# A change to a kernel

A Trainium2 kernel in raw Bass for eight cores. Each change is traced through the code before it is run; then its result is given, and at the end why.

## The inputs

From the reference program:

~~~python
D_MODEL = 1024
BATCH = 16
SEQ = 2048
DEPTH = 1
NSA_HEADS = 8
NSA_KV_HEADS = 2
NSA_GROUP = NSA_HEADS // NSA_KV_HEADS
HEAD_DIM = 64
CMP_BLOCK = 32
CMP_STRIDE = 16
CMP_HIDDEN = 256
SEL_BLOCK = 64
SEL_TOPK = 8
WINDOW = 256
WIN_QBLOCK = 128
FORCE_SCORE = 1.0e4
RET_HEADS = 4
RET_QK_DIM = 64
RET_V_DIM = 128
RET_CHUNK = 128
D_FF = 4 * D_MODEL
ROPE_THETA = 10000.0
EPS = 1e-6
NEG_INF = -1.0e30
NSA_Q_DIM = NSA_HEADS * HEAD_DIM
NSA_KV_DIM = NSA_KV_HEADS * HEAD_DIM
NSA_GATE_DIM = 3 * NSA_HEADS
RET_QK_WIDTH = RET_HEADS * RET_QK_DIM
RET_V_WIDTH = RET_HEADS * RET_V_DIM
MIX_WIDTH = NSA_Q_DIM + RET_V_WIDTH
IN_SIZES = [NSA_Q_DIM, NSA_KV_DIM, NSA_KV_DIM, NSA_KV_DIM, NSA_KV_DIM, NSA_KV_DIM, NSA_KV_DIM,
            NSA_GATE_DIM, RET_QK_WIDTH, RET_QK_WIDTH, RET_V_WIDTH, RET_V_WIDTH]
IN_WIDTH = sum(IN_SIZES)
def setup_inputs(seed: int = 0) -> dict:
    key = jax.random.key(seed)
    ks = jax.random.split(key, 16)
    nrm = lambda k, shape, s: jax.random.normal(k, shape, jnp.float32) * s
    L = DEPTH
    return {
        "x": nrm(ks[0], (BATCH, SEQ, D_MODEL), 1.0),
        "ln1_w": 1.0 + nrm(ks[1], (L, D_MODEL), 0.02),
        "w_in": nrm(ks[2], (L, D_MODEL, IN_WIDTH), D_MODEL ** -0.5),
        "q_norm_w": 1.0 + nrm(ks[3], (L, HEAD_DIM), 0.02),
        "k_norm_w": 1.0 + nrm(ks[4], (L, 3, HEAD_DIM), 0.02),
        "cmp_pe_k": nrm(ks[5], (L, CMP_BLOCK, HEAD_DIM), 0.02),
        "cmp_pe_v": nrm(ks[6], (L, CMP_BLOCK, HEAD_DIM), 0.02),
        "cmp_wk1": nrm(ks[7], (L, CMP_BLOCK * HEAD_DIM, CMP_HIDDEN), (CMP_BLOCK * HEAD_DIM) ** -0.5),
        "cmp_wk2": nrm(ks[8], (L, CMP_HIDDEN, HEAD_DIM), CMP_HIDDEN ** -0.5),
        "cmp_wv1": nrm(ks[9], (L, CMP_BLOCK * HEAD_DIM, CMP_HIDDEN), (CMP_BLOCK * HEAD_DIM) ** -0.5),
        "cmp_wv2": nrm(ks[10], (L, CMP_HIDDEN, HEAD_DIM), CMP_HIDDEN ** -0.5),
        "ret_norm_w": 1.0 + nrm(ks[11], (L, RET_HEADS, RET_V_DIM), 0.02),
        "w_out": nrm(ks[12], (L, MIX_WIDTH, D_MODEL), MIX_WIDTH ** -0.5),
        "ln2_w": 1.0 + nrm(ks[13], (L, D_MODEL), 0.02),
        "w_up": nrm(ks[14], (L, D_MODEL, D_FF), D_MODEL ** -0.5),
        "w_down": nrm(ks[15], (L, D_FF, D_MODEL), D_FF ** -0.5),
    }
~~~

## The kernel

This version passes the check below. Parts that the changes do not touch are left out, as marked.

~~~python
from contextlib import ExitStack
import numpy as np
import concourse.bass as bass
import concourse.mybir as mybir
from concourse.bass_utils import run_bass_kernel_spmd
F32 = mybir.dt.float32
BF16 = mybir.dt.bfloat16
ALU = mybir.AluOpType
AF = mybir.ActivationFunctionType
NEG = -30000.0
S = 2048
D = 1024
CH = 512
NCH_FULL = S // CH
EPS = 1e-6
def _consts():
    c = {}
    c["c_ident"] = np.eye(128, dtype=np.float32)
    R = np.zeros((64, 64), np.float32)
    for m in range(32):
        R[m, m + 32] = -1.0
        R[m + 32, m] = 1.0
    rt = np.zeros((128, 128), np.float32)
# ... lines 24 to 44 left out
    E = np.zeros((32, S), np.float32)
# ... lines 46 to 59 left out
    bias = np.where(forced, 1.0e4, np.where(valid, 0.0, -1.0)).astype(np.float32)
    c["c_selbias"] = np.ascontiguousarray(bias.reshape(16, 128, 32).transpose(1, 0, 2))
    H = 4
# ... lines 63 to 77 left out
def build(NB=2, NCH=NCH_FULL, consts=None):
    nc = bass.Bass("TRN2", target_bir_lowering=False)
    gamma_c = consts["_gamma_c"]
    NT = NB * NCH
    def din(name, shape):
        return nc.dram_tensor(name, list(shape), F32, kind="ExternalInput").ap()
    x_d = din("x", [NB, S, D])
    w_in_d = din("w_in", [D, 2840])
# ... lines 86 to 92 left out
    lnw1_d = din("ln1_t", [128, 8])
    lnw2_d = din("ln2_t", [128, 8])
    qkw_d = din("qkw_t", [128, 4])
    pek_d = din("pek_t", [128, 16])
    pev_d = din("pev_t", [128, 16])
    retw_d = din("retw", [1, 512])
    cd = {k: din(k, v.shape) for k, v in consts.items() if not k.startswith("_")}
    out_d = nc.dram_tensor("out", [NB, S, D], F32, kind="ExternalOutput").ap()
    pe, act, dve, pool, sp = nc.tensor, nc.scalar, nc.vector, nc.gpsimd, nc.sync
    with ExitStack() as es:
        def sb(name, shape, dt=F32):
            return es.enter_context(nc.sbuf_tensor("sb_" + name, list(shape), dt))[:]
        ident = sb("ident", [128, 128], BF16)
        rt = sb("rt", [128, 128], BF16)
        onesb = sb("onesb", [128, 128], BF16)
        cos = sb("cos", [128, S], F32)
        sin = sb("sin", [128, S], F32)
        cmpmask = sb("cmpmask", [128, S], BF16)
# ... lines 111 to 117 left out
        lnw1 = sb("lnw1", [128, 8], F32)
        lnw2 = sb("lnw2", [128, 8], F32)
        qkw = sb("qkw", [128, 4], F32)
        pek = sb("pek", [128, 16], BF16)
        pev = sb("pev", [128, 16], BF16)
# ... lines 123 to 126 left out
        epsb = sb("epsb", [128, 1], F32)
        biasH = sb("biasH", [128, 4], F32)
# ... lines 129 to 139 left out
        xh = sb("xh", [128, 4, D], F32)
        tokb = sb("tokb", [128, 4, D], BF16)
        T8 = [sb(f"T8_{i}", [128, 8, CH], BF16) for i in range(2)]
        QT = sb("QT", [96, 8, CH], BF16)
# ... lines 144 to 150 left out
        ss = sb("ss", [128, 8 * NT], F32)
        rstd = sb("rstd", [128, 8 * NT], F32)
# ... lines 153 to 160 left out
        PT = [sb(f"PT{i}", [128, CH], BF16) for i in range(4)]
        HT = sb("HT", [128, 2, 64], BF16)
# ... lines 163 to 175 left out
        stv = sb("stv", [128, 4], F32)
        actT = [sb(f"actT{i}", [128, 4, CH], BF16) for i in range(2)]
        relu_t = sb("relu_t", [128, CH], F32)
        WS = [sb(f"WS{i}", [128, 4096], BF16) for i in range(4)]
        bank = [es.enter_context(nc.psum_tensor(f"pb{i}", [128, 512], F32))[:] for i in range(8)]
        bankh = [b.bitcast(BF16) for b in bank]
        names = ["const_in", "const_sw", "dve_init", "x_in", "xs_in", "x_out",
                 "pe_ln", "pe_proj", "pe_cmp", "pe_score", "pe_pv", "pe_ret", "pe_wout", "pe_up", "pe_down",
                 "act_ln", "act_proj", "act_cmp", "act_exp", "act_mask", "act_ret", "act_mix", "act_up",
                 "dve_ln", "dve_proj", "dve_cmp", "dve_branch", "dve_topk", "dve_ret", "dve_res",
                 "ws_in0", "ws_in1", "ws_in2", "ws_in3"]
        sems = {nm: es.enter_context(nc.semaphore(nm)) for nm in names}
        count = dict.fromkeys(names, 0)
        tok = {}
        def up(name, by=1):
            count[name] += by
            return sems[name], by
        def at(name):
            return sems[name], count[name]
        keys = ["CK0", "CV0"]
        for n in range(NT):
            keys += [(n, k) for k in ("S0", "S1", "S2", "S3", "S4", "S5", "CK", "CV", "O0", "O1")]
            for fc in range(8):
                keys += [(n, "U", fc), (n, "D", fc)]
        item = {k: i for i, k in enumerate(keys)}
        def wslot(key, pattern, **kw):
            return WS[item[key] % 4].rearrange(pattern, **kw)
        evac = [None] * 8
        turn = {"A": 0, "B": 0}
        def ring(which):
            turn[which] += 1
            return (turn[which] - 1) % 5 if which == "A" else 5 + (turn[which] - 1) % 3
        NTASK = 11
        KEY = ["S0"] * 4 + ["S1"] + ["S2"] * 2 + ["S3"] * 4
        COL = [0, 128, 256, 384, 0, 0, 256, 0, 128, 256, 384]
        WCOL = [0] * 4 + [1, 2, 3] + [None] * 4
        def rope_dst(n, i):
            t0 = (n % NCH) * CH
            if i < 4:
# ... lines 215 to 223 left out
            return (r[:, 2 * j, :], 0), (r[:, 2 * j + 1, :], 64)
        def attention_order(n):
            ci = n % NCH
            pieces = [("ret", n, s, p) for s in range(4) for p in range(9)][::-1]
# ... lines 228 to 256 left out
        def order():
            yield ("load",)
            yield ("init",)
            yield ("biasH", 0)
            yield ("wfree", "CK0")
            yield ("biasH", 1)
            yield ("wfree", "CV0")
            for n in range(NT):
                yield ("xload", n)
                yield ("tail", n)
                if n == 0:
                    for t in range(4):
                        yield ("ln", 0, "x", t)
                    for t in range(4):
                        yield ("T", 0, "x", t)
                for k in range(NTASK + 2):
                    yield ("proj", n, k)
                    if k == 4:
                        yield ("vc", n)
# ... lines 276 to 289 left out
                    yield ("rg", n, t)
                yield ("wfree", (n, "S5"))
                for kv in range(2):
                    yield ("cmp1", n, kv)
                    yield ("wfree", (n, "CK" if kv == 0 else "CV"))
                    yield ("cmp2", n, kv)
                yield ("cmp3", n)
# ... lines 297 to 329 left out
        def pe_program():
            for st in order():
                kind = st[0]
                if kind == "init":
                    pe.wait_ge(*tok["const", 0])
                    pe.wait_ge(*tok["const", 1])
                    pe.wait_ge(*tok["init"])
                elif kind == "biasH":
                    kv = st[1]
                    b = kv
                    pek_or_v = pev if kv else pek
                    w1 = wslot(keys[kv], "p (i m) -> p i m", i=16)
                    pe.wait_ge(*tok["w", keys[kv]])
                    for mh in range(2):
                        for i in range(16):
                            mm = pe.matmul(bank[kv][:, mh:mh + 1], w1[:, i, mh * 128:(mh + 1) * 128],
                                           pek_or_v[:, i:i + 1], start=i == 0, stop=i == 15, skip_group_check=True)
                    mm.then_inc(*up("pe_cmp"))
                    tok["bias", kv] = tok["wlast", keys[kv]] = at("pe_cmp")
                elif kind == "T":
                    _, n, what, t = st
                    for half in range(2):
                        b = ring("A")
                        pe.wait_ge(*tok["rows", n, what, t])
                        if what == "m":
                            pe.wait_ge(*tok["ret_out", n, t])
# ... lines 356 to 442 left out
                    mm.then_inc(*up("pe_proj"))
                    tok["rg", n, t] = b, at("pe_proj")
                    tok["wlast", (n, "S5")] = at("pe_proj")
                elif kind == "cmp1":
                    _, n, kv = st
                    key = (n, "CV" if kv else "CK")
                    src = vcw if kv else kcw
                    w1 = wslot(key, "p (i m) -> p i m", i=16)
                    pe.wait_ge(*tok["w", key])
                    pe.wait_ge(*tok["vc_rows" if kv else "kc_rows", n])
                    for mh in range(2):
                        b = ring("A")
                        pe.wait_ge(*evac[b])
                        for i in range(16):
                            mm = pe.matmul(bank[b][:, 0:64].rearrange("p (g c) -> p g c", g=2),
                                           w1[:, i, mh * 128:(mh + 1) * 128], src[:, :, 2 * i:2 * i + 512:16],
                                           start=i == 0, stop=i == 15, skip_group_check=True)
                        mm.then_inc(*up("pe_cmp"))
                        tok["hid", n, kv, mh] = b, at("pe_cmp")
                    tok["wlast", key] = at("pe_cmp")
                elif kind == "cmp2":
# ... lines 464 to 466 left out
                    for g in range(2):
                        b = ring("A")
                        pe.wait_ge(*evac[b])
                        for mh in range(2):
                            mm = pe.matmul(bank[b][0:64, 0:32], w2[:, mh, :], HT[:, mh, g * 32:(g + 1) * 32],
                                           start=mh == 0, stop=mh == 1, skip_group_check=True)
                        mm.then_inc(*up("pe_cmp"))
                        tok["kvcmp", n, kv, g] = b, at("pe_cmp")
                elif kind == "cmp3":
# ... lines 476 to 652 left out
        def act_program():
            slots = 0
            for st in order():
                kind = st[0]
                if kind == "init":
                    act.wait_ge(*tok["const", 0])
                    act.wait_ge(*tok["const", 1])
                    act.wait_ge(*tok["init"])
                elif kind == "ln":
                    _, n, what, t = st
                    col = 8 * n + (4 if what == "h" else 0) + t
# ... lines 664 to 666 left out
                    elif n > 0:
                        act.wait_ge(*tok["xs", n, t])
                    else:
                        act.wait_ge(*tok["x", n])
                    if ("rows_read", t) in tok:
                        act.wait_ge(*tok["rows_read", t])
                    act.activation(tokb[:, t, :], src, AF.Square,
                                   accum_out=ss[:, col:col + 1]).then_inc(*up("act_ln"))
                    act.wait_ge(*at("act_ln"))
                    act.activation(rstd[:, col:col + 1], ss[:, col:col + 1], AF.Sqrt, bias=epsb,
                                   scale=1.0 / D).then_inc(*up("act_ln"))
                    tok["sd", n, what, t] = at("act_ln")
                elif kind == "T" and st[2] == "m":
                    _, n, what, t = st
                    for half in range(2):
# ... lines 682 to 703 left out
                elif kind == "rope_norm":
                    _, n, j = st
                    if 0 <= j < NTASK and WCOL[j] is not None:
# ... lines 707 to 709 left out
                        if j >= 2 or n > 0:
                            act.wait_ge(*(tok["qn", n, j - 2] if j >= 2 else tok["qn", n - 1, 6]))
                        act.activation(rs, bank[b], AF.Ln, bias=epsb).then_inc(*up("act_proj"))
                        evac[b] = at("act_proj")
                        act.wait_ge(*at("act_proj"))
                        act.activation(rs, rs, AF.Exp, scale=-0.5).then_inc(*up("act_proj"))
                        tok["rs", n, j] = at("act_proj")
                    elif 0 <= j < NTASK:
# ... lines 718 to 740 left out
                    evac[b] = tok["rgs", n] = at("act_proj")
                elif kind == "cmp1":
                    _, n, kv = st
                    for mh in range(2):
                        b, ready = tok["hid", n, kv, mh]
                        act.wait_ge(*ready)
                        if n == 0 and kv == 0 and mh == 0:
                            act.wait_ge(*tok["biasH"])
                        act.activation(HT[:, mh, :], bank[b][:, 0:64], AF.Silu,
                                       bias=biasH[:, kv * 2 + mh:kv * 2 + mh + 1]).then_inc(*up("act_cmp"))
                        evac[b] = tok["hidT", n, kv] = at("act_cmp")
                elif kind in ("c_score", "w_score", "s_score"):
# ... lines 753 to 756 left out
                    if ("PT_read", slot) in tok:
                        act.wait_ge(*tok["PT_read", slot])
                    act.activation(PT[slot][:, lo:hi], bank[b][:, lo:hi], AF.Exp, scale=0.125).then_inc(*up("act_exp"))
                    evac[b] = tok["exp", st[1:], kind[0]] = at("act_exp")
                    tok["PT", st[1:], kind[0]] = slot, lo, hi
# ... lines 762 to 769 left out
                elif kind == "ret":
                    _, n, s, p = st
                    if p == 2:
# ... lines 773 to 779 left out
                        for hr in range(4):
                            a = act.activation(ysq[:, hr, :], bank[b][:, hr * 128:(hr + 1) * 128], AF.Square,
                                               accum_out=st1[:, n, s, 4 + hr:5 + hr])
                        a.then_inc(*up("act_ret"))
                        evac[b] = tok["stats", n, s] = at("act_ret")
                    elif p == 5:
                        act.wait_ge(*tok["var", n, s])
                        act.activation(stv, stv, AF.Sqrt, bias=epsb).then_inc(*up("act_ret"))
                        tok["ysd", n, s] = at("act_ret")
                        act.wait_ge(*tok["state", n, s])
                        act.activation(state_bf, state, AF.Copy).then_inc(*up("act_ret"))
                        tok["state_bf", n + (s == 3), (s + 1) % 4] = at("act_ret")
                    elif p == 7:
                        act.wait_ge(*tok["yscale", n, s])
                        act.wait_ge(*tok["stats", n, s])
                        for hr in range(4):
                            a = act.activation(ysb[s % 2][:, hr, :], ysb[s % 2][:, hr, :], AF.Identity,
                                               bias=st2[:, hr:hr + 1], scale=stv[:, hr:hr + 1])
                        a.then_inc(*up("act_ret"))
                        tok["ynorm", n, s] = at("act_ret")
                elif kind == "mix":
# ... lines 801 to 818 left out
        def dve_program():
            chains = 0
            for st in order():
                kind = st[0]
                if kind == "load":
# ... lines 824 to 830 left out
                    dve.memset(ss, 0.0)
                    dve.memset(st1, 0.0).then_inc(*up("dve_init"))
                    tok["init"] = at("dve_init")
                    evac[:] = [tok["init"]] * 8
                elif kind == "init":
                    dve.wait_ge(*tok["const", 0])
                    dve.wait_ge(*tok["const", 1])
                    dve.wait_ge(*tok["init"])
                elif kind == "biasH":
                    kv = st[1]
                    dve.wait_ge(*tok["bias", kv])
                    dve.tensor_copy(biasH[:, kv * 2:kv * 2 + 2], bank[kv][:, 0:2]).then_inc(*up("dve_cmp"))
                    evac[kv] = tok["biasH"] = at("dve_cmp")
                elif kind == "tail":
                    _, n = st
                    if n % NCH == 0:
# ... lines 847 to 859 left out
                elif kind == "ln":
                    _, n, what, t = st
                    col = 8 * n + (4 if what == "h" else 0) + t
                    src = xs if what == "x" and n > 0 else xh[:, t, :]
                    dve.wait_ge(*tok["sd", n, what, t])
                    dve.reciprocal(rstd[:, col:col + 1], rstd[:, col:col + 1]).then_inc(*up("dve_ln"))
                    dve.wait_ge(*at("dve_ln"))
                    dve.tensor_scalar(tokb[:, t, :], src, rstd[:, col:col + 1], None, ALU.mult).then_inc(*up("dve_ln"))
                    tok["rows", n, what, t] = at("dve_ln")
                elif kind == "T" and st[2] != "m":
                    _, n, what, t = st
                    lnw, dst = (lnw1, T8[0]) if what == "x" else (lnw2, T8[1])
                    for half in range(2):
                        b, ready = tok["T", n, what, t, half]
                        dve.wait_ge(*ready)
                        dve.tensor_tensor(dst[:, half * 4:(half + 1) * 4, t * 128:(t + 1) * 128],
                                          bankh[b][:, 0:512].rearrange("p (j q) -> p j q", j=4),
                                          lnw[:, half * 4:(half + 1) * 4].unsqueeze(2).broadcast_to([128, 4, 128]),
                                          ALU.mult).then_inc(*up("dve_ln"))
                        evac[b] = tok["feat", n, what, t] = at("dve_ln")
                elif kind == "rope_norm":
# ... lines 881 to 887 left out
                elif kind == "rope":
                    _, n, i = st
                    if 0 <= i < NTASK:
# ... lines 891 to 897 left out
                        dve.wait_ge(*ready)
                        dve.tensor_tensor(v, bank[b], sin[:, t0:t0 + CH], ALU.mult).then_inc(*up("dve_proj"))
                        evac[b] = at("dve_proj")
                        dve.wait_ge(*at("dve_proj"))
# ... lines 902 to 913 left out
                        tok["roped", n, i] = at("dve_proj")
                        if i == 4:
                            tok["kc_rows", n] = at("dve_proj")
                elif kind == "cmp2":
                    _, n, kv = st
                    c0 = 32 * (n % NCH) - 1
                    dst = vcmpT if kv else kcmpT
                    for g in range(2):
# ... lines 922 to 925 left out
                        else:
                            a = dve.tensor_copy(dst[:, g, c0:c0 + 32], bank[b][0:64, 0:32])
                        a.then_inc(*up("dve_cmp"))
                        evac[b] = tok["vcmpT" if kv else "kcmp", n, g] = at("dve_cmp")
                elif kind == "cmp3":
                    _, n = st
                    for g in range(2):
                        b, ready = tok["vcmp", n, g]
                        dve.wait_ge(*ready)
                        dve.tensor_copy(vcmp_aug[:, g, 0:64], bankh[b][:, 0:64]).then_inc(*up("dve_cmp"))
                        evac[b] = tok["vcmp_aug", n, g] = at("dve_cmp")
                elif kind == "branch":
# ... lines 938 to 949 left out
                    dve.wait_ge(*at("dve_branch"))
                    dve.reciprocal(rdi[x], rd[x]).then_inc(*up("dve_branch"))
                    dve.wait_ge(*at("dve_branch"))
                    dve.tensor_tensor(ff[x], rdi[x], gate, ALU.mult).then_inc(*up("dve_branch"))
# ... lines 954 to 986 left out
                elif kind == "ret":
                    _, n, s, p = st
                    y = ysb[s % 2]
                    if p == 0:
                        b, ready = tok["kzT", n, s]
                        dve.wait_ge(*ready)
                        dve.tensor_tensor(kz, bankh[b][:, 0:256].rearrange("p (h d) -> p h d", h=4),
                                          zeta8.unsqueeze(2).broadcast_to([128, 4, 64]), ALU.mult).then_inc(*up("dve_ret"))
                        evac[b] = tok["kz", n, s] = at("dve_ret")
                    elif p == 1:
                        for hr in range(4):
                            b, ready = tok["inner", n, s, hr]
                            dve.wait_ge(*ready)
                            dve.tensor_tensor(innb[hr], bank[b][:, 0:128], dmatp[:, hr, :],
                                              ALU.mult).then_inc(*up("dve_ret"))
                            evac[b] = tok["innb", n, s] = at("dve_ret")
                    elif p == 3:
                        dve.wait_ge(*tok["stats", n, s])
                        dve.tensor_scalar(stm, st1[:, n, s, 0:4], 1.0 / 128, None, ALU.mult).then_inc(*up("dve_ret"))
                        dve.wait_ge(*at("dve_ret"))
                        dve.tensor_tensor(stv, stm, stm, ALU.mult).then_inc(*up("dve_ret"))
                        dve.wait_ge(*at("dve_ret"))
                        dve.scalar_tensor_tensor(stv, st1[:, n, s, 4:8], 1.0 / 128, stv, ALU.mult,
                                                 ALU.subtract).then_inc(*up("dve_ret"))
                        tok["var", n, s] = at("dve_ret")
                    elif p == 4:
# ... lines 1013 to 1015 left out
                        for hr in range(4):
                            a = dve.scalar_tensor_tensor(state[:, hr, :], state[:, hr, :], gamma_c[hr],
                                                         bank[b][0:64, hr * 128:(hr + 1) * 128], ALU.mult, ALU.add)
                        a.then_inc(*up("dve_ret"))
                        evac[b] = tok["state", n, s] = at("dve_ret")
                    elif p == 6:
                        dve.wait_ge(*tok["ysd", n, s])
                        dve.reciprocal(stv, stv).then_inc(*up("dve_ret"))
                        dve.wait_ge(*at("dve_ret"))
                        dve.scalar_tensor_tensor(st2, stm, -1.0, stv, ALU.mult, ALU.mult).then_inc(*up("dve_ret"))
                        tok["yscale", n, s] = at("dve_ret")
                    elif p == 8:
                        dve.wait_ge(*tok["ynorm", n, s])
                        dve.wait_ge(*tok["rgs", n])
                        dve.tensor_tensor(y, y, retw.rearrange("p (h v) -> p h v", h=4),
                                          ALU.mult).then_inc(*up("dve_ret"))
                        dve.wait_ge(*at("dve_ret"))
                        dve.tensor_tensor(tokb[:, s, 512:1024].rearrange("p (h v) -> p h v", h=4), y,
                                          rgs[:, s, :].rearrange("p (h v) -> p h v", h=4),
                                          ALU.mult).then_inc(*up("dve_ret"))
                        tok["ret_out", n, s] = tok["ysb_read", s % 2] = at("dve_ret")
                elif kind == "wout":
                    _, n, t = st
                    if t == 0:
                        dve.wait_ge(*tok["x", n])
                    for nh in range(2):
                        b, ready = tok["wout", n, t, nh]
                        dst = xh[:, t, nh * 512:(nh + 1) * 512]
                        dve.wait_ge(*ready)
                        dve.tensor_tensor(dst, dst, bank[b], ALU.add).then_inc(*up("dve_res"))
                        evac[b] = tok["res", n, t] = tok["added", t, nh] = at("dve_res")
                elif kind == "down":
# ... lines 1048 to 1051 left out
                    dve.wait_ge(*tok["added", t, nh])
                    dve.tensor_tensor(dst, dst, bank[b], ALU.add).then_inc(*up("dve_res"))
                    evac[b] = tok["added", t, nh] = tok["done", n] = at("dve_res")
                yield
        def cols(w, a, b):
            return w[:, a:b].rearrange("(kc p) n -> p kc n", p=128)
        def pool_program():
            def load(i):
                key = keys[i]
                slot = WS[i % 4]
                name = f"ws_in{i % 4}"
                kind = key[1] if isinstance(key, tuple) else key[:2]
                w8 = slot.rearrange("p (kc n) -> p kc n", kc=8)
                if kind == "S1":
                    pool.dma_start(w8[:, :, 0:256], cols(w_in_d, 512, 768)).then_inc(*up(name, 16))
                elif kind in ("S0", "S2", "S3", "S4", "S5"):
                    c0 = {"S0": 0, "S2": 768, "S3": 1304, "S4": 1816, "S5": 2328}[kind]
                    pool.dma_start(w8, cols(w_in_d, c0, c0 + 512)).then_inc(*up(name, 16))
                elif kind in ("CK", "CV"):
                    wd = wk1_d if kind == "CK" else wv1_d
                    pool.dma_start(slot.rearrange("p (i m) -> p i m", i=16),
                                   wd.rearrange("(i p) m -> p i m", p=128)).then_inc(*up(name, 16))
                elif kind in ("O0", "O1"):
                    c0 = 512 * int(kind[1])
                    pool.dma_start(w8, cols(w_out_d, c0, c0 + 512)).then_inc(*up(name, 16))
                elif kind == "U":
                    c0 = key[2] * 512
                    pool.dma_start(w8, cols(w_up_d, c0, c0 + 512)).then_inc(*up(name, 16))
                else:
                    c0 = key[2] * 512
                    pool.dma_start(slot.rearrange("p (fs n) -> p fs n", fs=4),
                                   w_down_d[c0:c0 + 512, :].rearrange("(fs p) n -> p fs n", p=128)
                                   ).then_inc(*up(name, 16))
                tok["w", key] = at(name)
            for st in order():
                kind = st[0]
                if kind == "load":
                    for dst, key in ((ident, "c_ident"), (rt, "c_rt"), (onesb, "c_ones"), (cmpmask, "c_cmpmask"),
                                     (trile, "c_trile"), (trigt, "c_trigt"), (ovl, "c_ovl")):
                        pool.dma_start(dst, cd[key]).then_inc(*up("const_sw", 16))
                    for g in range(2):
                        pool.dma_start(ksT[64:96, g, :], cd["c_E"]).then_inc(*up("const_sw", 16))
                    pool.dma_start(pek, pek_d).then_inc(*up("const_sw", 16))
                    pool.dma_start(pev, pev_d).then_inc(*up("const_sw", 16))
                    pool.dma_start(wg, cols(w_in_d, 1280, 1304)).then_inc(*up("const_sw", 16))
                    pool.dma_start(wk2, wk2_d.rearrange("(mh p) d -> p mh d", p=128)).then_inc(*up("const_sw", 16))
                    pool.dma_start(wv2, wv2_d.rearrange("(mh p) d -> p mh d", p=128)).then_inc(*up("const_sw", 16))
                    tok["const", 0] = at("const_sw")
                    for i in range(4):
                        load(i)
                elif kind == "wfree":
                    i = item[st[1]] + 4
                    if i < len(keys):
                        pool.wait_ge(*tok["wlast", st[1]])
                        load(i)
                yield
        def sp_program():
            for st in order():
                kind = st[0]
                if kind == "load":
                    for dst, src in ((cos, cd["c_cos"]), (sin, cd["c_sin"]), (selbias, cd["c_selbias"]),
                                     (dmatp, cd["c_dmatp"]), (zeta8, cd["c_zeta8"]), (xit, cd["c_xi"]),
                                     (lnw1, lnw1_d), (lnw2, lnw2_d), (qkw, qkw_d),
                                     (retw, retw_d.broadcast_to([128, 512]))):
                        sp.dma_start(dst, src).then_inc(*up("const_in", 16))
                    tok["const", 1] = at("const_in")
                elif kind == "xload":
                    _, n = st
                    t0 = (n % NCH) * CH
                    if n > 0:
                        sp.wait_ge(*tok["stored", n - 1])
                    sp.dma_start(xh, x_d[n // NCH, t0:t0 + CH, :].rearrange("(t p) d -> p t d", p=128)
                                 ).then_inc(*up("x_in", 16))
                    tok["x", n] = at("x_in")
                elif kind == "xs":
                    _, n, t = st
                    r0 = (n % NCH) * CH + t * 128
                    sp.wait_ge(*(tok["rows", n, "x", t - 1] if t else tok["ret_out", n - 1, 3]))
                    sp.dma_start(xs, x_d[n // NCH, r0:r0 + 128, :]).then_inc(*up("xs_in", 16))
                    tok["xs", n, t] = at("xs_in")
                elif kind == "store":
                    _, n = st
                    t0 = (n % NCH) * CH
                    sp.wait_ge(*tok["done", n])
                    sp.dma_start(out_d[n // NCH, t0:t0 + CH, :].rearrange("(t p) d -> p t d", p=128), xh
                                 ).then_inc(*up("x_out", 16))
                    tok["stored", n] = at("x_out")
                elif kind == "end":
                    sp.wait_ge(*at("x_out"))
                yield
        programs = [pe_program(), act_program(), dve_program(), pool_program(), sp_program()]
# ... lines 1143 to 1146 left out
_CONSTS = None
def _host_inputs(inputs, NB, cores):
    global _CONSTS
    if _CONSTS is None:
        _CONSTS = _consts()
# ... lines 1152 to 1166 left out
    qkw = np.stack([qn, kn[0], kn[1], kn[2]], axis=1)
# ... lines 1168 to 1178 left out
def kernel(**inputs):
    global _CONSTS
    if _CONSTS is None:
        _CONSTS = _consts()
    n = 8
    NB = 2
    nc = build(NB=NB, NCH=NCH_FULL, consts=_CONSTS)
    maps = _host_inputs(inputs, NB, n)
    res = run_bass_kernel_spmd(nc, maps, core_ids=list(range(n)))
    out = np.concatenate([r["out"] for r in res.results], axis=0)
    return out.astype(np.float32)
~~~

## The check

Each version is built for the chip and then run in the instruction-level simulator with its race detector on. The run must end, and the outputs must be finite and agree with the reference within bounds. A version can fail by a data race, a semaphore race, a deadlock, NaN or inf, wrong values, a read of memory that it has not written, or a refusal by the build. The simulator fills memory that was never written with NaN and refuses most reads of bytes that still belong to an earlier tile.

## Change 1, to the kernel above

~~~diff
--- before.py
+++ after.py
@@ -97,6 +97,7 @@
     pev_d = din("pev_t", [128, 16])
     retw_d = din("retw", [1, 512])
     cd = {k: din(k, v.shape) for k, v in consts.items() if not k.startswith("_")}
+    kept_d = nc.dram_tensor("kept", [26, 128, 4096], BF16, kind="Internal").ap()
     out_d = nc.dram_tensor("out", [NB, S, D], F32, kind="ExternalOutput").ap()
     pe, act, dve, pool, sp = nc.tensor, nc.scalar, nc.vector, nc.gpsimd, nc.sync
     with ExitStack() as es:
@@ -179,11 +180,12 @@
         WS = [sb(f"WS{i}", [128, 4096], BF16) for i in range(4)]
         bank = [es.enter_context(nc.psum_tensor(f"pb{i}", [128, 512], F32))[:] for i in range(8)]
         bankh = [b.bitcast(BF16) for b in bank]
-        names = ["const_in", "const_sw", "dve_init", "x_in", "xs_in", "x_out",
+        names = ["const_in", "const_sw", "dve_init", "ident_in", "lnw1_in", "x_in0", "x_in1", "x_in2", "x_in3", "xs_in", "x_out",
                  "pe_ln", "pe_proj", "pe_cmp", "pe_score", "pe_pv", "pe_ret", "pe_wout", "pe_up", "pe_down",
                  "act_ln", "act_proj", "act_cmp", "act_exp", "act_mask", "act_ret", "act_mix", "act_up",
                  "dve_ln", "dve_proj", "dve_cmp", "dve_branch", "dve_topk", "dve_ret", "dve_res",
-                 "ws_in0", "ws_in1", "ws_in2", "ws_in3"]
+                 "ws_in0", "ws_in1", "ws_in2", "ws_in3", "kept_in0", "kept_in1", "kept_in2", "kept_in3",
+                 "kept_out0", "kept_out1", "kept_out2", "kept_out3"]
         sems = {nm: es.enter_context(nc.semaphore(nm)) for nm in names}
         count = dict.fromkeys(names, 0)
         tok = {}
@@ -192,12 +194,13 @@
             return sems[name], by
         def at(name):
             return sems[name], count[name]
-        keys = ["CK0", "CV0"]
+        keys = []
         for n in range(NT):
             keys += [(n, k) for k in ("S0", "S1", "S2", "S3", "S4", "S5", "CK", "CV", "O0", "O1")]
             for fc in range(8):
                 keys += [(n, "U", fc), (n, "D", fc)]
         item = {k: i for i, k in enumerate(keys)}
+        PER = 26
         def wslot(key, pattern, **kw):
             return WS[item[key] % 4].rearrange(pattern, **kw)
         evac = [None] * 8
@@ -257,10 +260,6 @@
         def order():
             yield ("load",)
             yield ("init",)
-            yield ("biasH", 0)
-            yield ("wfree", "CK0")
-            yield ("biasH", 1)
-            yield ("wfree", "CV0")
             for n in range(NT):
                 yield ("xload", n)
                 yield ("tail", n)
@@ -269,6 +268,7 @@
                         yield ("ln", 0, "x", t)
                     for t in range(4):
                         yield ("T", 0, "x", t)
+                    yield ("consts",)
                 for k in range(NTASK + 2):
                     yield ("proj", n, k)
                     if k == 4:
@@ -290,6 +290,8 @@
                     yield ("rg", n, t)
                 yield ("wfree", (n, "S5"))
                 for kv in range(2):
+                    if n == 0:
+                        yield ("bias", kv)
                     yield ("cmp1", n, kv)
                     yield ("wfree", (n, "CK" if kv == 0 else "CV"))
                     yield ("cmp2", n, kv)
@@ -331,21 +333,11 @@
             for st in order():
                 kind = st[0]
                 if kind == "init":
+                    pe.wait_ge(*tok["ident"])
+                    pe.wait_ge(*tok["init"])
+                elif kind == "consts":
                     pe.wait_ge(*tok["const", 0])
                     pe.wait_ge(*tok["const", 1])
-                    pe.wait_ge(*tok["init"])
-                elif kind == "biasH":
-                    kv = st[1]
-                    b = kv
-                    pek_or_v = pev if kv else pek
-                    w1 = wslot(keys[kv], "p (i m) -> p i m", i=16)
-                    pe.wait_ge(*tok["w", keys[kv]])
-                    for mh in range(2):
-                        for i in range(16):
-                            mm = pe.matmul(bank[kv][:, mh:mh + 1], w1[:, i, mh * 128:(mh + 1) * 128],
-                                           pek_or_v[:, i:i + 1], start=i == 0, stop=i == 15, skip_group_check=True)
-                    mm.then_inc(*up("pe_cmp"))
-                    tok["bias", kv] = tok["wlast", keys[kv]] = at("pe_cmp")
                 elif kind == "T":
                     _, n, what, t = st
                     for half in range(2):
@@ -443,6 +435,20 @@
                     mm.then_inc(*up("pe_proj"))
                     tok["rg", n, t] = b, at("pe_proj")
                     tok["wlast", (n, "S5")] = at("pe_proj")
+                elif kind == "bias":
+                    kv = st[1]
+                    key = (0, "CV" if kv else "CK")
+                    w1 = wslot(key, "p (i m) -> p i m", i=16)
+                    b = ring("A")
+                    pe.wait_ge(*tok["w", key])
+                    pe.wait_ge(*evac[b])
+                    for mh in range(2):
+                        for i in range(16):
+                            mm = pe.matmul(bank[b][:, mh:mh + 1], w1[:, i, mh * 128:(mh + 1) * 128],
+                                           (pev if kv else pek)[:, i:i + 1], start=i == 0, stop=i == 15,
+                                           skip_group_check=True)
+                    mm.then_inc(*up("pe_cmp"))
+                    tok["bias", kv] = b, at("pe_cmp")
                 elif kind == "cmp1":
                     _, n, kv = st
                     key = (n, "CV" if kv else "CK")
@@ -655,9 +661,10 @@
             for st in order():
                 kind = st[0]
                 if kind == "init":
+                    act.wait_ge(*tok["init"])
+                elif kind == "consts":
                     act.wait_ge(*tok["const", 0])
                     act.wait_ge(*tok["const", 1])
-                    act.wait_ge(*tok["init"])
                 elif kind == "ln":
                     _, n, what, t = st
                     col = 8 * n + (4 if what == "h" else 0) + t
@@ -667,15 +674,18 @@
                     elif n > 0:
                         act.wait_ge(*tok["xs", n, t])
                     else:
-                        act.wait_ge(*tok["x", n])
+                        act.wait_ge(*tok["x", n, t])
                     if ("rows_read", t) in tok:
                         act.wait_ge(*tok["rows_read", t])
                     act.activation(tokb[:, t, :], src, AF.Square,
                                    accum_out=ss[:, col:col + 1]).then_inc(*up("act_ln"))
                     act.wait_ge(*at("act_ln"))
-                    act.activation(rstd[:, col:col + 1], ss[:, col:col + 1], AF.Sqrt, bias=epsb,
+                    act.activation(rstd[:, col:col + 1], ss[:, col:col + 1], AF.Ln, bias=epsb,
                                    scale=1.0 / D).then_inc(*up("act_ln"))
-                    tok["sd", n, what, t] = at("act_ln")
+                    act.wait_ge(*at("act_ln"))
+                    act.activation(rstd[:, col:col + 1], rstd[:, col:col + 1], AF.Exp,
+                                   scale=-0.5).then_inc(*up("act_ln"))
+                    tok["rs1", n, what, t] = at("act_ln")
                 elif kind == "T" and st[2] == "m":
                     _, n, what, t = st
                     for half in range(2):
@@ -741,11 +751,11 @@
                     evac[b] = tok["rgs", n] = at("act_proj")
                 elif kind == "cmp1":
                     _, n, kv = st
+                    if n == 0:
+                        act.wait_ge(*tok["biasH", kv])
                     for mh in range(2):
                         b, ready = tok["hid", n, kv, mh]
                         act.wait_ge(*ready)
-                        if n == 0 and kv == 0 and mh == 0:
-                            act.wait_ge(*tok["biasH"])
                         act.activation(HT[:, mh, :], bank[b][:, 0:64], AF.Silu,
                                        bias=biasH[:, kv * 2 + mh:kv * 2 + mh + 1]).then_inc(*up("act_cmp"))
                         evac[b] = tok["hidT", n, kv] = at("act_cmp")
@@ -784,7 +794,9 @@
                         evac[b] = tok["stats", n, s] = at("act_ret")
                     elif p == 5:
                         act.wait_ge(*tok["var", n, s])
-                        act.activation(stv, stv, AF.Sqrt, bias=epsb).then_inc(*up("act_ret"))
+                        act.activation(stv, stv, AF.Ln, bias=epsb).then_inc(*up("act_ret"))
+                        act.wait_ge(*at("act_ret"))
+                        act.activation(stv, stv, AF.Exp, scale=-0.5).then_inc(*up("act_ret"))
                         tok["ysd", n, s] = at("act_ret")
                         act.wait_ge(*tok["state", n, s])
                         act.activation(state_bf, state, AF.Copy).then_inc(*up("act_ret"))
@@ -833,14 +845,11 @@
                     tok["init"] = at("dve_init")
                     evac[:] = [tok["init"]] * 8
                 elif kind == "init":
+                    dve.wait_ge(*tok["init"])
+                    dve.wait_ge(*tok["lnw1"])
+                elif kind == "consts":
                     dve.wait_ge(*tok["const", 0])
                     dve.wait_ge(*tok["const", 1])
-                    dve.wait_ge(*tok["init"])
-                elif kind == "biasH":
-                    kv = st[1]
-                    dve.wait_ge(*tok["bias", kv])
-                    dve.tensor_copy(biasH[:, kv * 2:kv * 2 + 2], bank[kv][:, 0:2]).then_inc(*up("dve_cmp"))
-                    evac[kv] = tok["biasH"] = at("dve_cmp")
                 elif kind == "tail":
                     _, n = st
                     if n % NCH == 0:
@@ -861,9 +870,7 @@
                     _, n, what, t = st
                     col = 8 * n + (4 if what == "h" else 0) + t
                     src = xs if what == "x" and n > 0 else xh[:, t, :]
-                    dve.wait_ge(*tok["sd", n, what, t])
-                    dve.reciprocal(rstd[:, col:col + 1], rstd[:, col:col + 1]).then_inc(*up("dve_ln"))
-                    dve.wait_ge(*at("dve_ln"))
+                    dve.wait_ge(*tok["rs1", n, what, t])
                     dve.tensor_scalar(tokb[:, t, :], src, rstd[:, col:col + 1], None, ALU.mult).then_inc(*up("dve_ln"))
                     tok["rows", n, what, t] = at("dve_ln")
                 elif kind == "T" and st[2] != "m":
@@ -914,6 +921,12 @@
                         tok["roped", n, i] = at("dve_proj")
                         if i == 4:
                             tok["kc_rows", n] = at("dve_proj")
+                elif kind == "bias":
+                    kv = st[1]
+                    b, ready = tok["bias", kv]
+                    dve.wait_ge(*ready)
+                    dve.tensor_copy(biasH[:, kv * 2:kv * 2 + 2], bank[b][:, 0:2]).then_inc(*up("dve_cmp"))
+                    evac[b] = tok["biasH", kv] = at("dve_cmp")
                 elif kind == "cmp2":
                     _, n, kv = st
                     c0 = 32 * (n % NCH) - 1
@@ -1020,8 +1033,6 @@
                         evac[b] = tok["state", n, s] = at("dve_ret")
                     elif p == 6:
                         dve.wait_ge(*tok["ysd", n, s])
-                        dve.reciprocal(stv, stv).then_inc(*up("dve_ret"))
-                        dve.wait_ge(*at("dve_ret"))
                         dve.scalar_tensor_tensor(st2, stm, -1.0, stv, ALU.mult, ALU.mult).then_inc(*up("dve_ret"))
                         tok["yscale", n, s] = at("dve_ret")
                     elif p == 8:
@@ -1036,8 +1047,7 @@
                         tok["ret_out", n, s] = tok["ysb_read", s % 2] = at("dve_ret")
                 elif kind == "wout":
                     _, n, t = st
-                    if t == 0:
-                        dve.wait_ge(*tok["x", n])
+                    dve.wait_ge(*tok["x", n, t])
                     for nh in range(2):
                         b, ready = tok["wout", n, t, nh]
                         dst = xh[:, t, nh * 512:(nh + 1) * 512]
@@ -1086,7 +1096,10 @@
             for st in order():
                 kind = st[0]
                 if kind == "load":
-                    for dst, key in ((ident, "c_ident"), (rt, "c_rt"), (onesb, "c_ones"), (cmpmask, "c_cmpmask"),
+                    pool.dma_start(ident, cd["c_ident"]).then_inc(*up("ident_in", 16))
+                    tok["ident"] = at("ident_in")
+                    load(0)
+                    for dst, key in ((rt, "c_rt"), (onesb, "c_ones"), (cmpmask, "c_cmpmask"),
                                      (trile, "c_trile"), (trigt, "c_trigt"), (ovl, "c_ovl")):
                         pool.dma_start(dst, cd[key]).then_inc(*up("const_sw", 16))
                     for g in range(2):
@@ -1097,38 +1110,64 @@
                     pool.dma_start(wk2, wk2_d.rearrange("(mh p) d -> p mh d", p=128)).then_inc(*up("const_sw", 16))
                     pool.dma_start(wv2, wv2_d.rearrange("(mh p) d -> p mh d", p=128)).then_inc(*up("const_sw", 16))
                     tok["const", 0] = at("const_sw")
-                    for i in range(4):
+                    for i in range(1, 4):
                         load(i)
                 elif kind == "wfree":
                     i = item[st[1]] + 4
-                    if i < len(keys):
+                    if i < PER:
                         pool.wait_ge(*tok["wlast", st[1]])
+                        pool.wait_ge(*tok["kept", i - 4])
                         load(i)
                 yield
         def sp_program():
+            def xload(n):
+                for t in range(4):
+                    r0 = (n % NCH) * CH + t * 128
+                    sp.dma_start(xh[:, t, :], x_d[n // NCH, r0:r0 + 128, :]).then_inc(*up(f"x_in{t}", 16))
+                    tok["x", n, t] = at(f"x_in{t}")
+            def keep(j):
+                sp.wait_ge(*tok["w", keys[j]])
+                sp.dma_start(kept_d[j], WS[j % 4]).then_inc(*up(f"kept_out{j % 4}", 16))
+                tok["kept", j] = at(f"kept_out{j % 4}")
             for st in order():
                 kind = st[0]
                 if kind == "load":
+                    sp.dma_start(lnw1, lnw1_d).then_inc(*up("lnw1_in", 16))
+                    tok["lnw1"] = at("lnw1_in")
+                    xload(0)
                     for dst, src in ((cos, cd["c_cos"]), (sin, cd["c_sin"]), (selbias, cd["c_selbias"]),
                                      (dmatp, cd["c_dmatp"]), (zeta8, cd["c_zeta8"]), (xit, cd["c_xi"]),
-                                     (lnw1, lnw1_d), (lnw2, lnw2_d), (qkw, qkw_d),
+                                     (lnw2, lnw2_d), (qkw, qkw_d),
                                      (retw, retw_d.broadcast_to([128, 512]))):
                         sp.dma_start(dst, src).then_inc(*up("const_in", 16))
                     tok["const", 1] = at("const_in")
+                elif kind == "consts":
+                    for j in range(2):
+                        keep(j)
                 elif kind == "xload":
                     _, n = st
-                    t0 = (n % NCH) * CH
                     if n > 0:
                         sp.wait_ge(*tok["stored", n - 1])
-                    sp.dma_start(xh, x_d[n // NCH, t0:t0 + CH, :].rearrange("(t p) d -> p t d", p=128)
-                                 ).then_inc(*up("x_in", 16))
-                    tok["x", n] = at("x_in")
+                        xload(n)
                 elif kind == "xs":
                     _, n, t = st
                     r0 = (n % NCH) * CH + t * 128
                     sp.wait_ge(*(tok["rows", n, "x", t - 1] if t else tok["ret_out", n - 1, 3]))
                     sp.dma_start(xs, x_d[n // NCH, r0:r0 + 128, :]).then_inc(*up("xs_in", 16))
                     tok["xs", n, t] = at("xs_in")
+                elif kind == "wfree":
+                    j = item[st[1]] + 2
+                    if j < PER:
+                        keep(j)
+                    i = item[st[1]] + 4
+                    j = i % PER
+                    if PER <= i < len(keys):
+                        sp.wait_ge(*tok["wlast", st[1]])
+                        sp.wait_ge(*tok["kept", j])
+                        if i - 4 < PER:
+                            sp.wait_ge(*tok["kept", i - 4])
+                        sp.dma_start(WS[i % 4], kept_d[j]).then_inc(*up(f"kept_in{i % 4}", 16))
+                        tok["w", keys[i]] = at(f"kept_in{i % 4}")
                 elif kind == "store":
                     _, n = st
                     t0 = (n % NCH) * CH
~~~

### Trace

1. Hunks, in order.
- `kept_d`: DRAM tensor [26, 128, 4096] BF16.
- Semaphores: `x_in` becomes `x_in0..3`. New: `ident_in`, `lnw1_in`, `kept_in0..3`, `kept_out0..3`.
- `keys` loses `CK0`/`CV0`; `PER = 26`. All `WS` slots shift by two items.
- `order()`: the two biasH steps and their wfree go; `consts` is added after the first T steps, and `bias` before the n = 0 `cmp1`.
- PE: init waits for ident and init; const waits move to `consts`; `bias` uses ring A.
- ACT: same wait move, `tok["x", n, t]`, Ln+Exp for Sqrt in ln and ret p5, and a `biasH` wait per kv.
- DVE: wait move, `lnw1`, both reciprocals removed, `bias` copy, per-t x wait in wout.
- Pool: ident and `load(0)` first; wfree only for i < 26, with a kept wait.
- SP: `xload`, `keep`, and reloads from `kept_d` into `WS`.

2. Item arithmetic. Per n there are 10 named keys plus 16 U/D keys, which is 26, matching `PER`. With NT = 8 there are 208 items. First trip: items 0..3 are S0, S1, S2, S3 in slots 0..3. Item 26 is (1,"S0") in slot 2, from `kept_d[0]`, which was kept from `WS[0]`. The last, item 207, takes slot 3 and j = 207 % 26 = 25. The index agrees with `PER`.

3. Does a slot get overwritten while `keep` still reads it? Load 4 into slot 0 waits for `tok["wlast", ...]` and `tok["kept", 0]`. The reload of item 26 into slot 2 waits for `wlast` of item 22, for `kept` 0, and, since 22 < 26, for `kept` 22. For i = 30, i-4 = 26 needs no kept wait, because item 26 was never kept. `pool.wait_ge(*tok["kept", i - 4])` and the SP twin close this.

4. Can the completion semaphores be confused? `kept_out0` is raised by keep(0), keep(4), and so on. keep(4) waits for load 4, which waited for `kept` 0, so only one is in flight. `kept_in` for one slot: the next reload waits for `wlast`, and PE's reading waited for the previous reload. The Trainium skill's DMA page asks for one semaphore per in-flight slot, waited at full multiples of 16. Here each slot and each kind has its own.

5. Does the reordering deadlock? The step loop itself (lines 1143 to 1146) is left out. On the printed order, keep(j) at wfree j-2 waits for load j, issued at wfree j-4, or at `load` for j ≤ 3. keep(0) and keep(1) come at `consts`, before any wfree. Pool's wait for `kept` of item m refers to wfree m-2. The SP reload waits only on earlier steps. Every wait names a token set earlier in the emission, so no cycle is visible. Some wfree positions are left out.

6. What does `keep` read? `sp.dma_start(kept_d[j], WS[j % 4])` reads all 4096 columns on 128 partitions. Writers by kind: S0, S2..S5, O and U write `w8` whole (8 × 512 = 4096). CK/CV write 16 × 256 = 4096. D writes 4 × 1024 = 4096. S1 is different: `pool.dma_start(w8[:, :, 0:256], cols(w_in_d, 512, 768))` writes 8 × 256 = 2048 columns; columns 256..511 of each kc stay untouched.

7. Has anything else written those columns of slot 1 beforehand? Item 1 is S1, and it is the first load into `WS[1]`: `load(0)` fills slot 0, then `for i in range(1, 4)` fills slots 1, 2, 3. Before the change S1 was item 3, and also the first tenant of its slot; what changes is that the whole tile is now read. Lines 824 to 830 (DVE memsets at `load`) are left out; a memset of `WS` there would be unordered with Pool's loads, since Pool issues them at `load` with no wait on `init`. No printed line fills these bytes. keep(1) waits only for `tok["w", keys[1]]`, the S1 load, and then reads 2048 never-written columns of 128 partitions. This happens on every schedule, at `consts`.

8. Would the data matter further on? (1,"S1") is reloaded whole from `kept_d[1]`. `COL[4] = 0` and the load is 256 wide, so PE seems to use only 0..255; the proj and vc lines are left out. The unwritten half probably never reaches an output, so values could be finite. The read itself is of unwritten memory all the same.

9. Start-up after moving const waits. PE's T needs `ident` (waited at init) and rows. DVE's T needs `lnw1` (waited). ACT's ln needs `epsb`, whose writer is in left-out lines, and `ss`, memset before `tok["init"]`. rt, cos, masks and qkw are first used after `consts`. `tail` at n = 0 now precedes the const waits; its body is left out and decides nothing here. `lnw2` is covered by `const`.

10. Ln+Exp. ACT issues Square, waits, Ln, waits on `at("act_ln")`, then Exp in place; DVE waits for `rs1`. exp(-0.5·ln(v+eps)) replaces the reciprocal of a square root. In p5 the two activations on `stv` are separated by a wait, and p6 waits for `ysd`. p7's ACT reading of `stv` waits for `yscale`, which follows `ysd`. Sound.

11. `bias`. PE waits for weights and `evac[b]`. Each mh has its own column, and the first column is finished when the second `start` clears bits; the PSUM page of the Trainium skill says bits are cleared and data is not. DVE copies [128, 2] after `ready` and sets `evac[b]` in the same step; `biasH` is waited on by ACT at n = 0 for each kv. `wlast` for CK is still set at `cmp1`, later on the same in-order PE. `x_in{t}` feeds both ln and wout with its own count. The kept copies are BF16 to BF16, so HWDGE needs no cast.

12. Weighing. Slot reuse, semaphores and numerics close by quoted waits. One fault is certain and early: keep(1) copies the whole of `WS[1]` after a load that wrote half of it. Forecast: the simulator stops there on a read of never-written SBUF. The remaining chance is that a plain copy of such bytes is tolerated, in which case they stay in unused columns.

Verdict before the run: it reads memory that it has not written, or goes out of bounds (chance of passing: 9 in 100).

### Result

The version read memory that it had not written, or went out of bounds.

~~~text
RuntimeError: Attempt to read data for sbuf tensor sb_WS1 (id: 95) accessed memory that's partially uninitialized
~~~

## Trying a fix

Steps 6 and 7 found this fault. The message's sb_WS1 is WS[1], slot of item 1, S1; "partially" is its 2048 unwritten columns of 4096. Loading 512 columns from c0 = 512 fills the tile, so both `keep` and reload stay whole; no other key writes less.

~~~diff
--- before.py
+++ after.py
@@ -1073,8 +1073,6 @@
                 kind = key[1] if isinstance(key, tuple) else key[:2]
                 w8 = slot.rearrange("p (kc n) -> p kc n", kc=8)
-                if kind == "S1":
-                    pool.dma_start(w8[:, :, 0:256], cols(w_in_d, 512, 768)).then_inc(*up(name, 16))
-                elif kind in ("S0", "S2", "S3", "S4", "S5"):
-                    c0 = {"S0": 0, "S2": 768, "S3": 1304, "S4": 1816, "S5": 2328}[kind]
+                if kind in ("S0", "S1", "S2", "S3", "S4", "S5"):
+                    c0 = {"S0": 0, "S1": 512, "S2": 768, "S3": 1304, "S4": 1816, "S5": 2328}[kind]
                     pool.dma_start(w8, cols(w_in_d, c0, c0 + 512)).then_inc(*up(name, 16))
                 elif kind in ("CK", "CV"):
~~~

Columns 512 to 1023 exist in the 2840-wide w_in, and 8 × 512 fills all 4096 columns of the slot. The first 256 columns of each kc keep their values and places, and the semaphore still gains 16. No space is added. The remaining risk is a fault hidden behind this stop, most likely in left-out proj, tail or wfree lines; the printed waits close. Chance of passing: 84 in 100.

The patched version passed the check.

The run confirms the cause and the patch in the simulator; the patched version was not run on a chip. It cures the fault, since the S1 load now writes all that `keep` reads, and adds no wait. It gives up the narrow S1 load: 256 further columns per kc come from w_in, and the copies still carry that half. No printed place needs the same mend.

## Why change 1 failed

The deciding rule is the check's own: unwritten memory may as a rule not be read. Before the change no printed line read the half of the slot that the S1 load leaves unwritten, and PE's reads of S1 passed with the same half-wide load.

On a chip, the stale half would be copied to `kept_d[1]` and back into columns the S1 load never fills. PE's S1 reads are in left-out lines, but the passing kernel loaded the same 256 columns per kc, so only the checker would object, as far as the printed code shows.

The trace in hindsight. The forecast was right, by the right cause. Steps 6 and 7 decided it, and both hold. Step 7's account of S1 as item 3 and first tenant of its slot before the change agrees with the old `keys` (CK0, CV0, S0, S1).

Step 7's doubt about a memset in the left-out lines is settled: the bytes were unwritten. Steps 5, 8 and 9 rested partly on left-out lines. That the reordering, Ln+Exp and the bias moves are sound is supported by the patched version, which passed in the simulator with them unchanged.

To carry over. When a change adds a copy of a whole reused buffer, add up for every kind of tenant the bytes its load writes, above all for the first tenant of each slot, and compare with the bytes the copy reads.
